# A change to a kernel

A Trainium2 kernel in raw Bass. Each change is traced through the code before it is run; then its result is given, and at the end why.

## The inputs

From the reference program:

~~~python
D_MODEL = 1024
BATCH = 1
SEQ = 256
DEPTH = 2
D_MIX = D_MODEL
D_ATTN = D_MIX // 2
D_CONV = D_MIX - D_ATTN
N_HEADS = 4
QK_NOPE = 128
QK_ROPE = 64
V_HEAD = D_ATTN // N_HEADS
Q_LORA = 256
KV_LORA = 128
CONV_WIDTH = 3
D_IN = Q_LORA + KV_LORA + QK_ROPE + 3 * D_CONV
ROPE_BASE = 10000.0
Q_BLOCK = 128
D_FF = 2816
N_EXPERTS = 8
TOP_K = 2
D_FF_EXPERT = 3584
N_DENSE = (DEPTH + 1) // 2
N_MOE = DEPTH // 2
RMS_EPS = 1e-6
LN_EPS = 1e-5
DEEPNORM_ALPHA = (2 * DEPTH) ** 0.25
DEEPNORM_BETA = (8 * DEPTH) ** -0.25
ADA_INIT_SCALE = 0.1
kernel_name = "hybrid_mla_shortconv_moe_deepnorm_adaln"
_drawn_inputs = setup_inputs
def setup_inputs(seed: int = 0) -> dict:
    key = jax.random.key(seed)
    ks = iter(jax.random.split(key, 32))
    nrm = lambda shape, std: jax.random.normal(next(ks), shape, jnp.float32) * std
    gain = lambda shape: 1.0 + nrm(shape, 0.01)
    L = DEPTH
    x = nrm((BATCH, SEQ, D_MODEL), 1.0)
    c = nrm((BATCH, D_MODEL), 1.0)
    positions = (jnp.arange(SEQ, dtype=jnp.int32)[None, :]
                 + jax.random.randint(next(ks), (BATCH, 1), 0, 1024, dtype=jnp.int32))
    b_ada = nrm((L, 6, D_MODEL), 0.01)
    b_ada = b_ada.at[:, 2].add(1.0).at[:, 5].add(1.0).reshape(L, 6 * D_MODEL)
    return {
        "x": x,
        "c": c,
        "positions": positions,
        "w_in": nrm((L, D_MODEL, D_IN), D_MODEL ** -0.5),
        "q_norm_g": gain((L, Q_LORA)),
        "kv_norm_g": gain((L, KV_LORA)),
        "w_uq": nrm((L, Q_LORA, N_HEADS * (QK_NOPE + QK_ROPE)), Q_LORA ** -0.5),
        "w_ukv": nrm((L, KV_LORA, N_HEADS * (QK_NOPE + V_HEAD)), KV_LORA ** -0.5),
        "conv_w": nrm((L, CONV_WIDTH, D_CONV), CONV_WIDTH ** -0.5),
        "mix_norm_g": gain((L, D_MIX)),
        "w_o": nrm((L, D_MIX, D_MODEL), D_MIX ** -0.5 * DEEPNORM_BETA),
        "w_ada": nrm((L, D_MODEL, 6 * D_MODEL), D_MODEL ** -0.5 * ADA_INIT_SCALE),
        "b_ada": b_ada,
        "ln1_g": gain((L, D_MODEL)),
        "ln1_b": nrm((L, D_MODEL), 0.01),
        "ln2_g": gain((L, D_MODEL)),
        "ln2_b": nrm((L, D_MODEL), 0.01),
        "ffn_w_gate": nrm((N_DENSE, D_MODEL, D_FF), D_MODEL ** -0.5),
        "ffn_w_up": nrm((N_DENSE, D_MODEL, D_FF), D_MODEL ** -0.5),
        "ffn_w_down": nrm((N_DENSE, D_FF, D_MODEL), D_FF ** -0.5 * DEEPNORM_BETA),
        "moe_router_w": nrm((N_MOE, D_MODEL, N_EXPERTS), D_MODEL ** -0.5),
        "moe_router_b": nrm((N_MOE, N_EXPERTS), 0.01),
        "moe_w_gate": nrm((N_MOE, N_EXPERTS, D_MODEL, D_FF_EXPERT), D_MODEL ** -0.5),
        "moe_w_up": nrm((N_MOE, N_EXPERTS, D_MODEL, D_FF_EXPERT), D_MODEL ** -0.5),
        "moe_w_down": nrm((N_MOE, N_EXPERTS, D_FF_EXPERT, D_MODEL), D_FF_EXPERT ** -0.5 * DEEPNORM_BETA),
    }
def setup_inputs(seed=0):
    import zlib
    import numpy as np
    out = dict(_drawn_inputs(seed))
    spreads = {}
    factors = {'q_norm_g': 6.894,
     'kv_norm_g': 8.0,
     'mix_norm_g': 8.0,
     'ln1_g': 2.713,
     'ln2_g': 3.415,
     'moe_router_b': 31.567,
     'ln2_b': 2.863}
    for name, (base, spread) in spreads.items():
        noise = np.random.default_rng([zlib.crc32(name.encode()), seed]).standard_normal(out[name].shape)
        drawn = base * np.exp(spread * noise) if base else spread * noise
        out[name] = __import__('jax').numpy.asarray(drawn.astype(out[name].dtype))
    for name, factor in factors.items():
        out[name] = (out[name] * factor).astype(out[name].dtype)
    return out
~~~

## The kernel

This version passes the check below. Parts that the changes do not touch are left out, as marked.

~~~python
from contextlib import ExitStack
import numpy as np
import concourse.bass as bass
from concourse import mybir
F32 = mybir.dt.float32
F32R = mybir.dt.float32r
I32 = mybir.dt.int32
ALU = mybir.AluOpType
ACT = mybir.ActivationFunctionType
AX_X = mybir.AxisListType.X
P = 128
D = 1024
KC = D // P
T = 256
TT = T // P
L = 2
HEADS, NOPE, ROPE, VH = 4, 128, 64, 128
HALF = ROPE // 2
# ... lines 19 to 21 left out
CC = D_CONV // P
FF = 2816
FF_STEPS = FF // 256
E = 8
FE = 3584
E_STEPS = FE // 512
# ... lines 28 to 30 left out
ALPHA = float((2 * L) ** 0.25)
# ... lines 32 to 37 left out
UNIT = 1024
SRING = 4
HEAD = 4
SCATTER_BANKS = ((5, 6), (7, 2))
GATE_BANKS = (0, 7)
FF_UNITS = 6 * FF_STEPS
E_UNITS = 12 * E_STEPS
# ... lines 45 to 64 left out
        scale = 2.0 ** (bits - 1 - np.floor(np.log2(abs(rest))))
        part = float(np.floor(rest * scale) / scale)
# ... lines 67 to 70 left out
def ff_first_unit(s):
    return 0 if s == 0 else 4 + 6 * (s - 1)
def moe_first_unit(j):
    return 0 if j == 0 else 8 + 12 * (j - 1)
def trunk(nc, a, out):
    with ExitStack() as ctx:
        def sb(name, shape, dt=F32, stack=ctx):
            return stack.enter_context(nc.sbuf_tensor(name, shape, dt))
        sems = {}
        def sem(name):
            sems[name] = ctx.enter_context(nc.semaphore(name))
            return sems[name]
        ps = ctx.enter_context(nc.psum_tensor("ps", [P, 8, 512], F32))
# ... lines 84 to 87 left out
        x_sb = sb("x_sb", [P, TT, D])
        yv = sb("yv", [P, TT, D])
        h_t = sb("h_t", [P, KC, T])
        ln_g = sb("ln_g", [P, D])
        ln_b = sb("ln_b", [P, D])
        gate1 = sb("gate1", [P, D])
        gate2 = sb("gate2", [P, D])
# ... lines 95 to 100 stand in the diff
        before = sb("before", [P, P])
        slot_no = sb("slot_no", [P, P])
# ... lines 103 to 114 left out
        eps = sb("eps", [P, 3])
        stats = sb("stats", [P, TT, 2, 6])
        meanvar = sb("meanvar", [P, TT, 2])
        std = sb("std", [P, TT])
        rstd = sb("rstd", [P, TT])
# ... lines 120 to 123 left out
        grr = sb("grr", [P, 2, TT])
# ... lines 125 to 158 left out
        v_sb = sb("v_sb", [P, TT, HEADS * VH], stack=mix)
        gb_t = sb("gb_t", [P, CC, T], stack=mix)
# ... lines 161 to 165 left out
        rp_q = cv[:, :, :].rearrange("p k (t h r) -> p k t h r", t=TT, h=HEADS)
        p0 = zn[:, :, :].rearrange("p t n -> p (t n)")[:, 0:HEADS * P].rearrange("p (h s) -> p h s", h=HEADS)
# ... lines 168 to 174 stand in the diff
        h_lo = sb("h_lo", [P, KC, T], F32R, ff)
        sil = sb("sil", [P, 512], stack=ff)
        hid_hi = sb("hid_hi", [P, 512], F32R, ff)
        hid_lo = sb("hid_lo", [P, 512], F32R, ff)
        hid = h_t[:, 4:8, P:T]
# ... lines 180 to 191 left out
        unit_hi, unit_lo, unit_used = sem("unit_hi"), sem("unit_lo"), sem("unit_used")
        prm_loaded, x_loaded, ln_loaded, rt_loaded = (sem("prm_loaded"), sem("x_loaded"), sem("ln_loaded"),
# ... lines 194 to 198 left out
        xn_ready, fold_ready = sem("xn_ready"), sem("fold_ready")
        x_ready, xt_mm, ht_ready = sem("x_ready"), sem("xt_mm"), sem("ht_ready")
        ht2_ready, h_hi_ready, h_lo_ready = sem("ht2_ready"), sem("h_hi_ready"), sem("h_lo_ready")
# ... lines 202 to 215 left out
        attn_mm, attn_sq, attn_scaled, ya_mm = sem("attn_mm"), sem("attn_sq"), sem("attn_scaled"), sem("ya_mm")
        var_ready, std_ready = sem("var_ready"), sem("std_ready")
# ... lines 218 to 223 left out
        xg_mm, xg_ready, xg_hi_ready, xg_lo_ready = (sem("xg_mm"), sem("xg_ready"), sem("xg_hi_ready"),
# ... lines 225 to 230 stand in the diff
        def strip_src(l, n):
            vec, kh = n // 2, n % 2
            return a["w_ada"][l][kh * 512:(kh + 1) * 512, vec * D:(vec + 1) * D].rearrange("(c p) n -> p c n", p=P)
        def win_src(l, lo, hi):
            return a["w_in"][l][:, lo:hi].rearrange("(c p) n -> p c n", p=P)
# ... lines 236 to 246 left out
        for l in range(L):
# ... lines 248 to 259 left out
                load_ada(l, n)
# ... lines 261 to 267 stand in the diff
                        cols = slice(s * 256, (s + 1) * 256)
                        loads.append((("gu", s), [
                            (0, 2048, KC, a["ffn_w_gate"][0][:, cols].rearrange("(c p) n -> p c n", p=P)),
                            (2048, 4096, KC, a["ffn_w_up"][0][:, cols].rearrange("(c p) n -> p c n", p=P))],
                            (unit_used, ff_first_unit(s) + 4)))
# ... lines 273 to 289 left out
        def low_of(name):
            return low[place_of[name]][:, :]
# ... lines 292 to 300 left out
        for j in range(E_STEPS + 1):
            if j < E_STEPS:
# ... lines 303 to 308 stand in the diff
            base = PRM_AT[name] + l * dict(SMALL)[name] + k
# ... lines 310 to 312 left out
        def _(sp):
            sp.dma_start(c_col[:, :], a["c"].rearrange("a (k p) -> p (a k)", p=P),
                         allow_slow_non_contiguous=True).then_inc(c_loaded, 16)
            for n, (name, parts, _) in enumerate(loads):
# ... lines 317 to 319 left out
                for lo, hi, chunks, src in parts:
                    dst = raw[n % RING][:, lo:hi].rearrange("p (c n) -> p c n", c=chunks)
                    sp.dma_start(dst, src).then_inc(half_full[n] if n < EARLY and lo == 0 else slot_full[n % RING], 16)
                if name == ("ada", 0, 1):
                    for t in range(TT):
                        sp.dma_start(x_sb[:, t, :], a["x"][0, t * P:(t + 1) * P, :]).then_inc(x_loaded, 16)
# ... lines 326 to 381 left out
        def _(act):
            count = [0]
            def link(ins):
                count[0] += 1
                ins.then_inc(act_order, 1)
                act.wait_ge(act_order, count[0])
            def ada_init(k):
                if k >= 2:
                    act.wait_ge(bank7_full, bank7(("ada", (k - 2) // VECS, (k - 2) % VECS,
                                                   1 if (k - 2) % VECS in GATES else 0)) + 1)
                act.activation(ada_acc[:, k % 2, :], ada_bias[:, :], ACT.Copy, scale=ident[:, k:k + 1]).then_inc(ada_set, 1)
            def drain_ada(l, vec, part=0):
                use = bank7(("ada", l, vec, part))
                act.wait_ge(bank7_full, use + 1)
                if vec in GATES:
                    act.activation((gate1 if vec == 2 else gate2)[:, part * 512:(part + 1) * 512], ps[:, 7, :],
                                   ACT.Copy).then_inc(bank7_free, 1)
                else:
                    row = {0: 0, 1: 1, 3: 2, 4: 3}[vec]
                    one = vec in (1, 4)
                    act.activation(modc[:, l, row, :], ps[:, 7, 0:KC], ACT.Identity,
                                   bias=ones[:, 0:1] if one else eps[:, 2:3]).then_inc(bank7_free, 1)
# ... lines 404 to 428 stand in the diff
                for dst, src in ((ln_g, a[f"ln{k % 2 + 1}_g"]), (ln_b, a[f"ln{k % 2 + 1}_b"])):
                    act.dma_start(dst[:, :], src[k // 2:k // 2 + 1, :].to_broadcast([P, D])).then_inc(ln_loaded, 16)
            act.wait_ge(bias_zero, 1)
            act.dma_start(ada_bias[0:L * VECS, :], a["b_ada"].rearrange("l (v n) -> (l v) n", n=D)).then_inc(bias_loaded, 16)
# ... lines 433 to 447 left out
            act.wait_ge(bank7_full, bank7("params") + 1)
# ... lines 449 to 455 stand in the diff
                for t in range(TT):
                    act.wait_ge(za_mm, TT * l + t + 1)
                    act.activation(v_sb[:, t, 0:Q_LORA], ps[:, 4 + t, 0:Q_LORA], ACT.Square,
                                   accum_out=ssq[:, 0, t:t + 1])
                    act.activation(v_sb[:, t, Q_LORA:Q_LORA + KV_LORA], ps[:, 4 + t, Q_LORA:Q_LORA + KV_LORA], ACT.Square,
# ... lines 461 to 463 left out
                act.activation(rms[:, 1, :], ssq[:, 1, :], ACT.Sqrt, scale=1.0 / KV_LORA, bias=eps[:, 0:1]).then_inc(rms_ready, 1)
                act.wait_ge(zb_mm, l + 1)
                act.activation(gb_t[:, :, :].rearrange("p c t -> p (c t)"), ps[:, 0:2, :].rearrange("p b n -> p (b n)"),
                               ACT.Copy).then_inc(gb_ready, 1)
                ln_rows(2 * l)
                act.wait_ge(zc_mm, l + 1)
                act.activation(gc_t[:, :, :].rearrange("p c t -> p (c t)"), ps[:, 2:4, :].rearrange("p b n -> p (b n)"),
                               ACT.Copy).then_inc(gc_ready, 1)
# ... lines 472 to 502 left out
                for t in range(TT):
                    act.wait_ge(yc_mm, TT * l + t + 1)
                    for half, bank in enumerate(((0, 1), (3, 6))[t]):
                        e = act.activation(yv[:, t, half * 512:(half + 1) * 512], ps[:, bank, :], ACT.Copy,
                                           scale=grr[:, 0, t:t + 1])
# ... lines 508 to 513 left out
                act.activation(p_t0[:, :, 0:P], ps[:, 0, :].rearrange("p (h q) -> p h q", h=HEADS), ACT.Copy).then_inc(pt_ready, 1)
                act.wait_ge(pt_mm, 3 * l + 3)
                act.activation(p_t1[:, :, :], ps[:, 3, :].rearrange("p (h q) -> p h q", h=HEADS), ACT.Copy).then_inc(pt_ready, 1)
# ... lines 517 to 520 left out
                act.activation(sq[:, 2:4, :], ps[:, 4, :].rearrange("p (h q) -> p h q", h=2), ACT.Square).then_inc(attn_sq, 1)
# ... lines 522 to 528 stand in the diff
                if s >= 1:
                    act.wait_ge(hid_done, s)
                act.activation(sil[:, :], ps[:, 0, :], ACT.Silu).then_inc(silu_done, 1)
            def ff_hid(s):
                act.wait_ge(hid_done, s + 1)
                if s >= 1:
                    act.wait_ge(unit_used, ff_first_unit(s + 1))
                act.activation(hid_hi[:, :].rearrange("p (f n) -> p f n", f=4), hid, ACT.Copy).then_inc(hid_hi_ready, 1)
            def ff_unit(name, lo, u):
                if lo == 0:
                    wait_load(act, name)
                if u >= SRING:
                    act.wait_ge(unit_used, u - SRING + 1)
                act.activation(w_hi[:, u % SRING, :], slot_of(name)[:, lo:lo + UNIT], ACT.Copy).then_inc(unit_hi, 1)
            def drain_ff_ada(i):
                l, n = FF_ADA[i][1:]
# ... lines 545 to 557 stand in the diff
                        drain_ff_ada(s - 1)
                    u += 4
                if s >= 1:
                    for k in range(2):
                        ff_unit(("dn", s - 1), k * UNIT, u + k)
                if s == FF_STEPS:
                    ff_hid(s - 1)
                    drain_ff_ada(s - 1)
                if s < FF_STEPS:
# ... lines 567 to 575 stand in the diff
                    act.wait_ge(slot_full[moe_slot(m)], moe_full(i, m))
                act.wait_ge(unit_used, i * E_UNITS + (FF_UNITS + k - SRING + 1))
                act.activation(w_hi[:, (FF_UNITS + k) % SRING, :],
# ... lines 579 to 584 stand in the diff
                act.wait_ge(xg_mm, i + 1)
                for c in range(KC // 2):
                    e = act.activation(xg[:, c, :], ps[:, 5, c * P:(c + 1) * P], ACT.Identity,
                                       scale=modf[:, 3, 1, c:c + 1], bias=modf[:, 3, 0, c:c + 1])
                e.then_inc(xg_ready, 1)
                act.wait_ge(xg_ready, i + 1)
                act.activation(xg_hi[:, 0:KC // 2, :], xg[:, 0:KC // 2, :], ACT.Copy).then_inc(xg_hi_ready, 1)
            gathered(0)
            def item(i, head, tail):
# ... lines 594 to 617 left out
                act.wait_ge(unit_used, i * E_UNITS + (FF_UNITS + E_UNITS))
                for half in range(2):
                    act.activation(y_hi[half], ps[:, 3 + half, :].rearrange("p (f n) -> p f n", f=4), ACT.Copy).then_inc(y_ready, 1)
# ... lines 621 to 628 left out
            def overflow(r):
                with act.If(n_items > E + r):
                    item(E + r, False, False)
# ... lines 632 to 638 stand in the diff
            def link(ins):
                count[0] += 1
                ins.then_inc(dve_order, 1)
                dve.wait_ge(dve_order, count[0])
            def ada_part(l, n, first, last):
# ... lines 644 to 646 left out
                for c in range(first, last):
# ... lines 648 to 660 left out
                    ins = dve.scalar_tensor_tensor(acc, w[:, c, :], c_act[:, 4 * kh + c:4 * kh + c + 1], acc, ALU.mult, ALU.add)
                    if c < (2 if k < EARLY else 3):
                        link(ins)
                    else:
# ... lines 665 to 690 stand in the diff
                scale = modc[:, l, row + 1, :]
                dve.tensor_tensor(modf[:, v, 1, :], prm_col((v - 1) // 2, name + "_g", 0, KC), scale, ALU.mult)
# ... lines 693 to 715 stand in the diff
            for n in range(4):
                ada(0, n)
            def residual(k, t):
                dst = x_res[:, t, :] if k == 2 else x_sb[:, t, :]
                dve.wait_ge(xn_ready, TT * k + t + 1)
                dve.wait_ge(ln_loaded, 32 * (k + 1))
                if k == 2:
                    link(dve.scalar_tensor_tensor(dst, yv[:, t, :], ALPHA, ln_g[:, :], ALU.mult, ALU.mult))
                    dve.scalar_tensor_tensor(dst, ln_b[:, :], ALPHA, dst, ALU.mult, ALU.add).then_inc(x_ready, 1)
                else:
                    link(dve.tensor_tensor(dst, yv[:, t, :], ln_g[:, :], ALU.mult))
                    dve.tensor_tensor(dst, dst, ln_b[:, :], ALU.add).then_inc(x_ready, 1)
            def angle_table():
# ... lines 729 to 731 left out
                for t in range(TT):
                    for k in range(2):
                        ins = dve.tensor_scalar(ang[:, k, t, :], freq[:, :], pos_f[:, t:t + 1], None, ALU.mult)
# ... lines 735 to 744 left out
            def rotate(dst1, dst2, x1, x2, cos, sin, tmp):
                dve.tensor_tensor(tmp[0], x1, cos, ALU.mult)
                dve.tensor_tensor(tmp[1], x2, sin, ALU.mult)
                dve.tensor_tensor(tmp[2], x2, cos, ALU.mult)
# ... lines 749 to 757 stand in the diff
                for t in range(TT):
# ... lines 759 to 823 left out
                for t in range(TT):
# ... lines 825 to 827 left out
                    for h in range(HEADS):
                        ins = dve.tensor_scalar(p[:, h, :], p[:, h, :], rden[:, t, h:h + 1], None, ALU.mult)
                    ins.then_inc(prob_ready, 1)
# ... lines 831 to 834 left out
                for h in range(HEADS):
                    ins = dve.tensor_scalar(a_t[:, h, :], ps[:, 2 + 2 * (h // 2), (h % 2) * T:(h % 2 + 1) * T],
                                            prm_col(l, "mix_norm_g", h), None, ALU.mult)
                ins.then_inc(attn_scaled, 1)
# ... lines 839 to 841 left out
                dve.wait_ge(bank7_free, bank7(("ada", l, 2, 1)) + 1)
                for t in range(TT):
                    link(dve.tensor_tensor(yv[:, t, :], yv[:, t, :], gate1[:, :], ALU.mult))
# ... lines 845 to 861 stand in the diff
                                  w_hi[:, u % SRING, :].bitcast(F32), ALU.subtract).then_inc(unit_lo, 1)
# ... lines 863 to 866 left out
            def hidden_lo(n, value):
                dve.wait_ge(hid_hi_ready, n + 1)
# ... lines 869 to 881 stand in the diff
                        ada_part(*FF_ADA[s][1:], k, k + 1)
                    u += 4
                if s >= 1:
                    for k in range(2):
                        ff_unit(("dn", s - 1), k * UNIT, u + k)
                if s in (2, 3):
                    residual(0, s - 2)
                if s < FF_STEPS:
                    if s >= 1:
                        dve.wait_ge(hid_lo_ready, s)
# ... lines 892 to 908 stand in the diff
                dve.wait_ge(unit_hi, i * E_UNITS + (FF_UNITS + k + 1))
# ... lines 910 to 922 stand in the diff
                ins = dve.max(top[:, t, :], logit[:, t, :])
            link(ins)
            for t in range(TT):
                dve.tensor_scalar(expo[:, t, :], logit[:, t, :], top[:, t, 0:1], None, ALU.subtract).then_inc(rel_ready, 1) \
                    if t == TT - 1 else dve.tensor_scalar(expo[:, t, :], logit[:, t, :], top[:, t, 0:1], None, ALU.subtract)
                dve.tensor_scalar(above[:, t, :], logit[:, t, :], top[:, t, 1:2], None, ALU.is_gt)
                ins = dve.tensor_scalar(pads[:, 0, t, E:], logit[:, t, :], top[:, t, 1:2], None, ALU.is_equal)
# ... lines 930 to 937 left out
            for t in range(TT):
                ins = dve.scalar_tensor_tensor(chosen[:, t, :], pads[:, 1, t, E:], n_above[:, t:t + 1],
# ... lines 940 to 1088 left out
        def _(pe):
# ... lines 1090 to 1118 left out
                m.then_inc(bank7_full, 1)
            def warm(n, bank, l):
# ... lines 1121 to 1158 stand in the diff
                def channels(name, bank):
                    wait_load(pe, name)
# ... lines 1161 to 1262 left out
                for h in range(HEADS):
                    bank, o = 2 + 2 * (h // 2), (h % 2) * T
# ... lines 1265 to 1276 left out
                oa = slot_of(("oa", l)).rearrange("p (c n) -> p c n", c=4)
# ... lines 1278 to 1328 stand in the diff
                    ff_rows(s, 0, 0)
# ... lines 1330 to 1332 left out
                    ff_rows(s, 1, 1)
                else:
                    ff_ada(s - 1, 0)
# ... lines 1336 to 1353 stand in the diff
            pe.matmul(ps[:, 4, 64 + E:64 + 2 * E], ones[:, :], chosen[:, 0, :], start=False, stop=True)
# ... lines 1355 to 1366 left out
            def item(i, head, tail):
# ... lines 1368 to 1372 left out
                def rows(j, what, bank):
                    for k in range(4):
                        hi, lo = unit(moe_first_unit(j) + 4 * what + k)
# ... lines 1376 to 1462 left out
~~~

## The check

Each version is built for the chip and then run in the instruction-level simulator with its race detector on. The run must end, and the outputs must be finite and agree with the reference within bounds. A version can fail by a data race, a semaphore race, a deadlock, NaN or inf, wrong values, a read of memory that it has not written, or a refusal by the build. The simulator fills memory that was never written with NaN and refuses most reads of bytes that still belong to an earlier tile.

## Change 1, to the kernel above

~~~diff
--- before.py
+++ after.py
@@ -95,6 +95,7 @@
         ada_acc = sb("ada_acc", [P, 2, D])
         ada_bias = sb("ada_bias", [P, D])
         c_col = sb("c_col", [P, KC])
+        att_tmp = sb("att_tmp", [P, D])
         ident = sb("ident", [P, P])
         ones = sb("ones", [P, P])
         causal = sb("causal", [P, P])
@@ -168,7 +169,6 @@
         p1, cv_t, a_t = gb_t, gc_t, cv
         p_t0, p_t1 = qn_t, kn_t[:, :, 0:P]
         sq = h_t[:, 0:CC, :]
-        att_tmp = (v_sb[:, :, :].rearrange("p t n -> p (t n)"), gb_t[:, :, :].rearrange("p c t -> p (c t)"))
         ff = ExitStack()
         w_hi = sb("w_hi", [P, SRING, UNIT], F32R, ff)
         h_hi = sb("h_hi", [P, KC, T], F32R, ff)
@@ -225,6 +225,7 @@
                                                      sem("xg_lo_ready"))
         y_ready, y_lo_ready, scatter_mm, acc_ready = (sem("y_ready"), sem("y_lo_ready"), sem("scatter_mm"),
                                                       sem("acc_ready"))
+        ff_mm = sem("ff_mm")
         res_added, z_ready = sem("res_added"), sem("z_ready")
         xg2_ready, xg2_hi = sem("xg2_ready"), sem("xg2_hi")
         out_done = sem("out_done")
@@ -261,7 +262,7 @@
             load_pe(("oc", l), [(0, SLOT, 4, a["w_o"][l][512:1024, :].rearrange("(c p) n -> p c n", p=P))],
                     (yc_mm, TT * (l + 1)))
             load_pe(("oa", l), [(0, SLOT, 4, a["w_o"][l][0:512, :].rearrange("(c p) n -> p c n", p=P))],
-                    (ya_mm, TT * (l + 1)))
+                    (ya_mm, 2 * TT * (l + 1)))
             if l == 0:
                 for s in range(FF_STEPS + 1):
                     if s < FF_STEPS:
@@ -303,6 +304,16 @@
                 e_loads += [("g", j), ("u", j)]
             if j >= 1:
                 e_loads.append(("d", j - 1))
+        HT, HT2 = (0, 8, 20, 32), (0, 8, 12, 16)
+        ACT_C, DVE_C = (0, 1, 4, 5), (2, 3, 6, 7)
+        def chunk_ready(v, t, c):
+            if v >= 1 and t == 0:
+                return ht_ready, HT[v] + c + 1
+            if c in ACT_C:
+                return ht_ready, HT[v] + (8 if v else 4 * t) + ACT_C.index(c) + 1
+            return ht2_ready, HT2[v] + (0 if v else 4 * t) + DVE_C.index(c) + 1
+        def side(h, b):
+            return h[:, :, P:T].rearrange("p (a b c) t -> p a b c t", a=2, b=2)[:, :, b, :, :]
         def bank7(use):
             return BANK7.index(use)
         def prm_col(l, name, k=0, n=1):
@@ -404,25 +415,27 @@
                 k = l * VECS + vec
                 if part == (1 if vec in GATES else 0) and k + 2 < L * VECS:
                     ada_init(k + 2)
-            def modulate(v, l, row, last):
+            def modulate(v, l, row, last, t):
                 if v == 0:
                     act.wait_ge(bank7_free, bank7(last) + 1)
                     shift, scale = modc[:, l, row, :], modc[:, l, row + 1, :]
                 else:
                     act.wait_ge(fold_ready, v)
                     shift, scale = modf[:, v, 0, :], modf[:, v, 1, :]
-                for n, c0 in enumerate((0, 4)):
-                    act.wait_ge(xt_mm, KC * v + c0 + 2)
-                    for c in (c0, c0 + 1):
-                        act.activation(h_t[:, c, :], ps[:, c // 2, (c % 2) * T:(c % 2) * T + T], ACT.Identity,
-                                       scale=scale[:, c:c + 1], bias=shift[:, c:c + 1]).then_inc(ht_ready, 1)
-                    if v == 1:
-                        act.wait_ge(ht_ready, KC // 2 * v + 2 * n + 2)
-                        act.activation(h_hi[:, c0:c0 + 2, :], h_t[:, c0:c0 + 2, :], ACT.Copy).then_inc(h_hi_ready, 1)
-            def layer_std(k):
-                for t in range(TT):
-                    act.wait_ge(var_ready, TT * k + t + 1)
-                    act.activation(std[:, t:t + 1], meanvar[:, t, 1:2], ACT.Sqrt, bias=eps[:, 1:2]).then_inc(std_ready, 1)
+                tok = slice(t * P, (t + 1) * P)
+                for c in range(KC) if v >= 1 and t == 0 else ACT_C:
+                    act.wait_ge(xt_mm, TT * KC * v + KC * t + c + 1)
+                    act.activation(h_t[:, c, tok], ps[:, c // 2, (c % 2) * T + t * P:(c % 2) * T + (t + 1) * P], ACT.Identity,
+                                   scale=scale[:, c:c + 1], bias=shift[:, c:c + 1]).then_inc(ht_ready, 1)
+                if v == 1:
+                    act.wait_ge(ht_ready, HT[v] + (8 if t == 0 else 12))
+                    if t == 0:
+                        act.activation(h_hi[:, :, tok], h_t[:, :, tok], ACT.Copy).then_inc(h_hi_ready, 1)
+                    else:
+                        act.activation(side(h_hi, 0), side(h_t, 0), ACT.Copy).then_inc(h_hi_ready, 1)
+            def layer_std(k, t):
+                act.wait_ge(var_ready, TT * k + t + 1)
+                act.activation(std[:, t:t + 1], meanvar[:, t, 1:2], ACT.Sqrt, bias=eps[:, 1:2]).then_inc(std_ready, 1)
             def ln_rows(k):
                 if k >= 1:
                     act.wait_ge(x_ready, TT * k)
@@ -449,7 +462,14 @@
             act.activation(prm[:, :], ps[:, 7, 0:PRM], ACT.Copy).then_inc(bank7_free, 1)
             drain_ada(0, 1)
             def mixer(l):
-                modulate(2 * l, l, 0, ("ada", l, 1, 0))
+                if l == 0:
+                    modulate(0, 0, 0, ("ada", 0, 1, 0), 0)
+                    modulate(0, 0, 0, ("ada", 0, 1, 0), 1)
+                else:
+                    layer_std(1, 0)
+                    modulate(2, 1, 0, None, 0)
+                    layer_std(1, 1)
+                    modulate(2, 1, 0, None, 1)
                 if l == 0:
                     act.wait_ge(angles, 1)
                     act.activation(trig[:, :, :, :], ang[:, :, :, :], ACT.Sin).then_inc(trig_ready, 1)
@@ -522,7 +542,6 @@
                 act.wait_ge(bank7_full, bank7(("ssq_attn", l)) + 1)
                 act.activation(gstd[:, 1, :], ps[:, 7, 0:TT], ACT.Sqrt, scale=1.0 / 512,
                                bias=eps[:, 0:1]).then_inc(bank7_free, 1)
-                layer_std(2 * l)
             mixer(0)
             def ff_silu(s):
                 act.wait_ge(unit_used, ff_first_unit(s) + 4)
@@ -545,13 +564,18 @@
                 if n % 2:
                     for part in range(2 if n // 2 in GATES else 1):
                         drain_ada(l, n // 2, part)
-            ff_unit(("gu", 0), 0, 0)
-            modulate(1, 0, 2, None)
+            for k in range(4):
+                ff_unit(("gu", 0), k * UNIT, k)
+            layer_std(0, 0)
+            modulate(1, 0, 2, None, 0)
+            layer_std(0, 1)
+            modulate(1, 0, 2, None, 1)
             for s in range(FF_STEPS + 1):
                 u = ff_first_unit(s)
                 if s < FF_STEPS:
-                    for k in range(1 if s == 0 else 0, 4):
-                        ff_unit(("gu", s), k * UNIT, u + k)
+                    for k in range(4):
+                        if s >= 1:
+                            ff_unit(("gu", s), k * UNIT, u + k)
                         if s >= 1 and k == 2:
                             ff_hid(s - 1)
                     if s >= 1:
@@ -567,9 +591,7 @@
                     ff_silu(s)
                 if s == 4:
                     ln_rows(1)
-            layer_std(1)
             mixer(1)
-            modulate(3, 1, 2, None)
             def moe_hi(i, k):
                 m = k // 4
                 if k % 4 == 0:
@@ -579,6 +601,10 @@
                                raw[moe_slot(m)][:, (k % 4) * UNIT:(k % 4 + 1) * UNIT], ACT.Copy).then_inc(unit_hi, 1)
             for k in range(HEAD):
                 moe_hi(0, k)
+            layer_std(2, 0)
+            modulate(3, 1, 2, None, 0)
+            layer_std(2, 1)
+            modulate(3, 1, 2, None, 1)
             act.wait_ge(rel_ready, 1)
             act.activation(expo[:, :, :], expo[:, :, :], ACT.Exp).then_inc(expo_ready, 1)
             def gathered(i):
@@ -632,7 +658,8 @@
                     if r + 1 < OVER:
                         overflow(r + 1)
             overflow(0)
-            layer_std(3)
+            layer_std(3, 0)
+            layer_std(3, 1)
         @block.vector
         def _(dve):
             count = [0]
@@ -665,26 +692,29 @@
                         ins.then_inc(ada_summed, 1)
             def ada(l, n):
                 ada_part(l, n, 0, 4)
-            def modulate(v, l, row, last):
+            def modulate(v, l, row, last, t):
                 if v == 0:
                     dve.wait_ge(bank7_free, bank7(last) + 1)
                     shift, scale = modc[:, l, row, :], modc[:, l, row + 1, :]
                 else:
                     shift, scale = modf[:, v, 0, :], modf[:, v, 1, :]
-                for n, c0 in enumerate((2, 6)):
-                    dve.wait_ge(xt_mm, KC * v + c0 + 2)
-                    for c in (c0, c0 + 1):
-                        dve.tensor_scalar(h_t[:, c, :], ps[:, c // 2, (c % 2) * T:(c % 2) * T + T],
-                                          scale[:, c:c + 1], shift[:, c:c + 1], ALU.mult,
-                                          ALU.add).then_inc(ht2_ready, 1)
-                    if v == 1:
-                        dve.wait_ge(ht2_ready, KC // 2 * v + 2 * n + 2)
-                        link(dve.tensor_copy(h_hi[:, c0:c0 + 2, :], h_t[:, c0:c0 + 2, :]))
-                        for c1 in (c0, c0 - 2):
-                            if c1 == c0 - 2:
-                                dve.wait_ge(h_hi_ready, n + 1)
-                            dve.tensor_tensor(h_lo[:, c1:c1 + 2, :], h_t[:, c1:c1 + 2, :],
-                                              h_hi[:, c1:c1 + 2, :].bitcast(F32), ALU.subtract).then_inc(h_lo_ready, 1)
+                tok = slice(t * P, (t + 1) * P)
+                for c in DVE_C:
+                    dve.wait_ge(xt_mm, TT * KC * v + KC * t + c + 1)
+                    dve.tensor_scalar(h_t[:, c, tok], ps[:, c // 2, (c % 2) * T + t * P:(c % 2) * T + (t + 1) * P],
+                                      scale[:, c:c + 1], shift[:, c:c + 1], ALU.mult, ALU.add).then_inc(ht2_ready, 1)
+                if v == 1:
+                    dve.wait_ge(ht2_ready, HT2[v] + 4)
+                    link(dve.tensor_copy(side(h_hi, 1), side(h_t, 1)))
+                    for b in (1, 0):
+                        if b == 0:
+                            dve.wait_ge(h_hi_ready, 2)
+                        dve.tensor_tensor(side(h_lo, b), side(h_t, b), side(h_hi, b).bitcast(F32),
+                                          ALU.subtract).then_inc(h_lo_ready, 1)
+            def first_lo():
+                dve.wait_ge(h_hi_ready, 1)
+                dve.tensor_tensor(h_lo[:, :, 0:P], h_t[:, :, 0:P], h_hi[:, :, 0:P].bitcast(F32),
+                                  ALU.subtract).then_inc(h_lo_ready, 1)
             def fold(v):
                 l, row, name = v // 2, 2 * (v % 2), ("ln1", "ln2")[(v - 1) % 2]
                 dve.wait_ge(bank7_free, bank7(("ada", l, (1, 4)[v % 2], 0)) + 1)
@@ -693,23 +723,19 @@
                 link(dve.tensor_tensor(modf[:, v, 0, :], prm_col((v - 1) // 2, name + "_b", 0, KC), scale, ALU.mult))
                 dve.tensor_tensor(modf[:, v, 0, :], modf[:, v, 0, :], modc[:, l, row, :], ALU.add).then_inc(fold_ready, 1)
                 dve.wait_ge(fold_ready, v)
-            def layer_norm(k, gated):
-                for t in range(TT):
-                    y = yv[:, t, :]
-                    gated(t)
-                    if k == 1:
-                        link(dve.scalar_tensor_tensor(y, x_sb[:, t, :], ALPHA, y, ALU.mult, ALU.add))
-                    for half in range(2):
-                        ins = dve.bn_stats(stats[:, t, half, :], yv[:, t, half * 512:(half + 1) * 512])
-                    link(ins)
-                    dve.bn_aggr(meanvar[:, t, :], stats[:, t, :, :]).then_inc(var_ready, 1)
-                for t in range(TT):
-                    y = yv[:, t, :]
-                    dve.wait_ge(var_ready, TT * k + t + 1)
-                    dve.wait_ge(std_ready, TT * k + t + 1)
-                    link(dve.reciprocal(rstd[:, t:t + 1], std[:, t:t + 1]))
-                    ins = dve.tensor_scalar(y, y, meanvar[:, t, 0:1], rstd[:, t:t + 1], ALU.subtract, ALU.mult)
-                    ins.then_inc(xn_ready, 1)
+            def layer_norm(k, t, gated):
+                for half in range(2):
+                    cols = slice(half * 512, (half + 1) * 512)
+                    gated(t, half, cols)
+                    ins = dve.bn_stats(stats[:, t, half, :], yv[:, t, cols])
+                link(ins)
+                dve.bn_aggr(meanvar[:, t, :], stats[:, t, :, :]).then_inc(var_ready, 1)
+            def normalise(k, t):
+                y = yv[:, t, :]
+                dve.wait_ge(var_ready, TT * k + t + 1)
+                dve.wait_ge(std_ready, TT * k + t + 1)
+                link(dve.reciprocal(rstd[:, t:t + 1], std[:, t:t + 1]))
+                dve.tensor_scalar(y, y, meanvar[:, t, 0:1], rstd[:, t:t + 1], ALU.subtract, ALU.mult).then_inc(xn_ready, 1)
             dve.memset(cu[:, :, 0:2], 0.0)
             dve.wait_ge(consts, 1)
             dve.wait_ge(c_ready, 1)
@@ -749,9 +775,10 @@
                 link(dve.tensor_tensor(tmp[3], x1, sin, ALU.mult))
                 dve.tensor_tensor(dst1, tmp[0], tmp[1], ALU.subtract)
                 return dve.tensor_tensor(dst2, tmp[2], tmp[3], ALU.add)
-            def mixer(l):
-                modulate(2 * l, l, 0, ("ada", l, 1, 0))
+            def mixer(l, between, behind):
                 if l == 0:
+                    modulate(0, 0, 0, ("ada", 0, 1, 0), 0)
+                    modulate(0, 0, 0, ("ada", 0, 1, 0), 1)
                     angle_table()
                 dve.wait_ge(rms_ready, l + 1)
                 link(dve.reciprocal(rrms[:, :, :], rms[:, :, :]))
@@ -845,17 +872,23 @@
                     link(dve.scalar_tensor_tensor(yv[:, t, :], x_sb[:, t, :], ALPHA, yv[:, t, :], ALU.mult, ALU.add))
                 dve.wait_ge(bank7_free, bank7(("ssq_attn", l)) + 1)
                 link(dve.reciprocal(grr[:, 1, :], gstd[:, 1, :]))
-                def gated(t):
-                    dve.wait_ge(ya_mm, TT * l + t + 1)
-                    b = (0, 5)[t]
-                    tmp = att_tmp[t]
-                    link(dve.scalar_tensor_tensor(tmp, ps[:, b:b + 2, :].rearrange("p b n -> p (b n)"),
-                                                  grr[:, 1, t:t + 1], gate1[:, :], ALU.mult, ALU.mult))
-                    link(dve.tensor_tensor(yv[:, t, :], yv[:, t, :], tmp, ALU.add))
+                def gated(t, half, cols):
+                    dve.wait_ge(ya_mm, 2 * TT * l + 2 * t + half + 1)
+                    link(dve.scalar_tensor_tensor(att_tmp[:, cols], ps[:, (0, 5)[t] + half, :], grr[:, 1, t:t + 1],
+                                                  gate1[:, cols], ALU.mult, ALU.mult))
+                    link(dve.tensor_tensor(yv[:, t, cols], yv[:, t, cols], att_tmp[:, cols], ALU.add))
                 fold(2 * l + 1)
-                layer_norm(2 * l, gated)
-            dve.wait_ge(x_loaded, 16 * TT)
-            mixer(0)
+                between(0)
+                between(1)
+                layer_norm(2 * l, 0, gated)
+                normalise(2 * l, 0)
+                between(2)
+                between(3)
+                layer_norm(2 * l, 1, gated)
+                if l == 0:
+                    first_lo()
+                normalise(2 * l, 1)
+                behind()
             def ff_unit(name, lo, u):
                 dve.wait_ge(unit_hi, u + 1)
                 dve.tensor_tensor(low_of(name)[:, lo:lo + UNIT], slot_of(name)[:, lo:lo + UNIT],
@@ -869,13 +902,13 @@
                 dve.tensor_tensor(hid_lo[:, :].rearrange("p (f n) -> p f n", f=4), value,
                                   hid_hi[:, :].bitcast(F32).rearrange("p (f n) -> p f n", f=4),
                                   ALU.subtract).then_inc(hid_lo_ready, 1)
-            ff_unit(("gu", 0), 0, 0)
-            modulate(1, 0, 2, None)
+            dve.wait_ge(x_loaded, 16 * TT)
+            mixer(0, lambda k: ff_unit(("gu", 0), k * UNIT, k), lambda: modulate(1, 0, 2, None, 1))
             for s in range(FF_STEPS + 1):
                 u = ff_first_unit(s)
                 if s < FF_STEPS:
                     for k in range(4):
-                        if u + k > 0:
+                        if s >= 1:
                             ff_unit(("gu", s), k * UNIT, u + k)
                         if s >= 1 and k == 2:
                             hidden_lo(s - 1, hid)
@@ -892,17 +925,21 @@
                     hidden(s)
                 else:
                     hidden_lo(s - 1, hid)
-            dve.wait_ge(unit_used, FF_UNITS)
             dve.wait_ge(bank7_free, bank7(("ada", 0, 5, 1)) + 1)
-            def gated_ff(t):
-                link(dve.tensor_tensor(yv[:, t, :], ps[:, 3 + 2 * t:5 + 2 * t, :].rearrange("p b n -> p (b n)"),
-                                       gate2[:, :], ALU.mult))
+            def gated_ff(t, half, cols):
+                if t == 1 and half == 1:
+                    dve.wait_ge(unit_used, FF_UNITS)
+                else:
+                    dve.wait_ge(ff_mm, 2 * t + half + 1)
+                link(dve.tensor_tensor(yv[:, t, cols], ps[:, 3 + 2 * t + half, :], gate2[:, cols], ALU.mult))
+                link(dve.scalar_tensor_tensor(yv[:, t, cols], x_sb[:, t, cols], ALPHA, yv[:, t, cols], ALU.mult, ALU.add))
             fold(2)
             dve.wait_ge(x_ready, TT)
-            layer_norm(1, gated_ff)
             dve.memset(cu[:, :, 0:2], 0.0)
-            mixer(1)
-            modulate(3, 1, 2, None)
+            for t in range(TT):
+                layer_norm(1, t, gated_ff)
+                normalise(1, t)
+            modulate(2, 1, 0, None, 1)
             def moe_lo(i, k):
                 m = k // 4
                 q = (FF_UNITS + k) % SRING
@@ -910,13 +947,12 @@
                 part = slice((k % 4) * UNIT, (k % 4 + 1) * UNIT)
                 dve.tensor_tensor(low[moe_slot(m)][:, part], raw[moe_slot(m)][:, part],
                                   w_hi[:, q, :].bitcast(F32), ALU.subtract).then_inc(unit_lo, 1)
+            mixer(1, lambda k: moe_lo(0, k), lambda: modulate(3, 1, 2, None, 1))
             for ap in (pads[:], cnt[:]):
                 dve.memset(ap, 0.0)
             dve.memset(place[:, :, ITEMS:], -1.0)
             dve.memset(share[:, :, ITEMS:], 0.0)
             dve.tensor_copy(e_no[:, :], slot_no[:, 0:E])
-            for k in range(HEAD):
-                moe_lo(0, k)
             dve.wait_ge(logit_mm, 1)
             link(dve.tensor_copy(logit[:, :, :], ps[:, 4, 0:TT * E].rearrange("p (t e) -> p t e", t=TT)))
             for t in range(TT):
@@ -1121,38 +1157,38 @@
                 pe.wait_ge(bank7_free, bank7(("ada", l, 2, 0)) + 1)
                 for _ in range(n):
                     pe.matmul(ps[:, bank, :], ident[:, :], gate1[:, 0:512], start=True, stop=True)
-            def turn_input(v):
+            def turn_input(v, t):
                 x = yv if v >= 1 else x_sb
                 if v >= 1:
-                    pe.wait_ge(xn_ready, TT * v)
+                    pe.wait_ge(xn_ready, TT * (v - 1) + t + 1)
                 else:
                     pe.wait_ge(x_loaded, 16 * TT)
                 for c in range(KC):
-                    for t in range(TT):
-                        o = (c % 2) * T + t * P
-                        m = pe.transpose(ps[:, c // 2, o:o + P], x[:, t, c * P:(c + 1) * P], ident[:, :])
-                    m.then_inc(xt_mm, 1)
+                    o = (c % 2) * T + t * P
+                    pe.transpose(ps[:, c // 2, o:o + P], x[:, t, c * P:(c + 1) * P], ident[:, :]).then_inc(xt_mm, 1)
             pe.wait_ge(consts, 1)
             pe.wait_ge(ident_ready, 1)
             ada(0, 0)
             use_bank7("params")
             pe.wait_ge(prm_loaded, 16 * PRM_LOADS)
             pe.transpose(ps[:, 7, 0:PRM], prm_rows[:, :], ident[0:PRM, 0:PRM]).then_inc(bank7_full, 1)
-            turn_input(0)
+            turn_input(0, 0)
+            turn_input(0, 1)
             for _ in range(4):
                 pe.matmul(ps[:, 4, :], ident[:, :], x_sb[:, 0, 0:512], start=True, stop=True)
             ada(0, 1)
             def mixer(l):
                 if l >= 1:
-                    warm(11, 2, 1)
-                    turn_input(2 * l)
+                    warm(2, 2, 1)
+                    turn_input(2, 0)
                 wait_load(pe, ("wa", l))
                 wa = slot_of(("wa", l))[:, 0:KC * ZA].rearrange("p (c n) -> p c n", c=KC)
-                order = (0, 2, 1, 3, 4, 6, 5, 7)
+                order = ((0, 2, 1, 3, 4, 6, 5, 7), range(KC))[l]
                 for t in range(TT):
                     for n, c in enumerate(order):
-                        if t == 0:
-                            pe.wait_ge(ht2_ready if c % 4 >= 2 else ht_ready, KC * l + n // 2 + 1)
+                        if l == 1 and t == 0 and n == 6:
+                            turn_input(2, 1)
+                        pe.wait_ge(*chunk_ready(2 * l, t, c))
                         m = pe.matmul(ps[:, 4 + t, 0:ZA], h_t[:, c, t * P:(t + 1) * P], wa[:, c, :],
                                       start=(n == 0), stop=(n == KC - 1))
                     m.then_inc(za_mm, 1)
@@ -1278,51 +1314,72 @@
                 for t in range(TT):
                     for half in range(2):
                         for c in range(4):
+                            if t == 1 and half == 1 and c == 2:
+                                turn_input(2 * l + 1, 0)
                             m = pe.matmul(ps[:, (0, 5)[t] + half, :], a_t[:, c, t * P:(t + 1) * P],
                                           oa[:, c, half * 512:(half + 1) * 512], start=(c == 0), stop=(c == 3))
-                    m.then_inc(ya_mm, 1)
+                        m.then_inc(ya_mm, 1)
             def three(o, x_hi, x_lo, hi, lo, first, last):
                 pe.matmul(o, x_lo, hi, start=first, stop=False, skip_group_check=True)
                 pe.matmul(o, x_hi, lo, start=False, stop=False, skip_group_check=True)
                 return pe.matmul(o, x_hi, hi, start=False, stop=last, skip_group_check=True)
             mixer(0)
-            warm(6, 4, 0)
-            turn_input(1)
-            warm(3, 4, 0)
-            def ff_rows(s, what, bank):
+            def ff_rows(s, what, bank, toks=((0, T),), release=True):
                 for k in range(2):
-                    if s == 0 and what == 0:
-                        pe.wait_ge(h_lo_ready, 2 * k + 2)
                     u = ff_first_unit(s) + 2 * what + k
                     pe.wait_ge(unit_lo, u + 1)
                     hi = w_hi[:, u % SRING, :].rearrange("p (c n) -> p c n", c=4)
                     at = (2 * what + k) * UNIT
                     lo = low_of(("gu", s))[:, at:at + UNIT].rearrange("p (c n) -> p c n", c=4)
-                    for f in range(2):
-                        for c in range(4):
-                            cc, cols = 4 * k + c, slice(f * P, (f + 1) * P)
-                            m = three(ps[:, bank, f * T:(f + 1) * T], hi[:, c, cols], lo[:, c, cols],
-                                      h_hi[:, cc, :], h_lo[:, cc, :], k == 0 and f == 0 and c == 0,
-                                      k == 1 and f == 1 and c == 3)
-                    m.then_inc(unit_used, 1)
+                    for b, e in toks:
+                        for f in range(2):
+                            for c in range(4):
+                                cc, cols = 4 * k + c, slice(f * P, (f + 1) * P)
+                                m = three(ps[:, bank, f * T + b:f * T + e], hi[:, c, cols], lo[:, c, cols],
+                                          h_hi[:, cc, b:e], h_lo[:, cc, b:e], b == 0 and k == 0 and f == 0 and c == 0,
+                                          e == T and k == 1 and f == 1 and c == 3)
+                    if release:
+                        m.then_inc(unit_used, 1)
             def ff_down(s):
                 pe.wait_ge(hid_lo_ready, s + 1)
-                for f in range(2):
-                    u = (ff_first_unit(s + 1) + 4 if s < FF_STEPS - 1 else FF_UNITS - 2) + f
+                last = s == FF_STEPS - 1
+                def part(f, t, half):
+                    u = (FF_UNITS - 2 if last else ff_first_unit(s + 1) + 4) + f
                     pe.wait_ge(unit_lo, u + 1)
+                    x = slice(f * T + t * P, f * T + (t + 1) * P)
+                    cols = slice(half * 512, (half + 1) * 512)
+                    return three(ps[:, 3 + 2 * t + half, :], hid_hi[:, x], hid_lo[:, x], w_hi[:, u % SRING, cols],
+                                 low_of(("dn", s))[:, f * UNIT + half * 512:f * UNIT + (half + 1) * 512],
+                                 s == 0 and f == 0, last and f == 1)
+                if last:
                     for t in range(TT):
-                        x = slice(f * T + t * P, f * T + (t + 1) * P)
                         for half in range(2):
-                            cols = slice(half * 512, (half + 1) * 512)
-                            m = three(ps[:, 3 + 2 * t + half, :], hid_hi[:, x], hid_lo[:, x], w_hi[:, u % SRING, cols],
-                                      low_of(("dn", s))[:, f * UNIT + half * 512:f * UNIT + (half + 1) * 512], s == 0 and f == 0, s == FF_STEPS - 1 and f == 1)
-                    m.then_inc(unit_used, 1)
+                            for f in range(2):
+                                m = part(f, t, half)
+                            if t == 1 and half == 1:
+                                m.then_inc(unit_used, 2)
+                            else:
+                                m.then_inc(ff_mm, 1)
+                else:
+                    for f in range(2):
+                        for t in range(TT):
+                            for half in range(2):
+                                m = part(f, t, half)
+                        m.then_inc(unit_used, 1)
             def ff_ada(i, part):
                 l, n = FF_ADA[i][1:]
                 if n % 2 and (part == 0 or n // 2 in GATES):
                     ada(l, n // 2, part)
             for s in range(FF_STEPS + 1):
-                if s < FF_STEPS:
+                if s == 0:
+                    pe.wait_ge(h_lo_ready, 1)
+                    ff_rows(0, 0, 0, ((0, P),), False)
+                    turn_input(1, 1)
+                    ff_rows(0, 1, 1, ((0, P),), False)
+                    pe.wait_ge(h_lo_ready, 3)
+                    ff_rows(0, 0, 0, ((P, T),))
+                    ff_rows(0, 1, 1, ((P, T),))
+                elif s < FF_STEPS:
                     if s >= 1:
                         ff_ada(s - 1, 0)
                         pe.wait_ge(silu_done, s)
@@ -1336,18 +1393,17 @@
                 if s >= 1:
                     ff_down(s - 1)
             mixer(1)
-            warm(6, 4, 1)
-            turn_input(3)
-            pe.wait_ge(ht_ready, 2 * KC)
-            pe.wait_ge(ht2_ready, 2 * KC)
             pe.wait_ge(rt_loaded, 32)
             for t in range(TT):
                 o = ps[:, 4, t * E:(t + 1) * E]
+                if t == 1:
+                    turn_input(3, 1)
                 for c in range(KC):
+                    pe.wait_ge(*chunk_ready(3, t, c))
                     pe.matmul(o, h_t[:, c, t * P:(t + 1) * P], router_w[:, c, :], start=(c == 0), stop=False)
                 m = pe.matmul(o, ones[0:1, :], router_b[:, :], start=False, stop=True)
             m.then_inc(logit_mm, 1)
-            warm(3, 3, 1)
+            warm(2, 3, 1)
             pe.wait_ge(chosen_ready, 1)
             pe.matmul(ps[:, 4, 64:64 + E], before[:, :], chosen[:, 0, :], start=True, stop=True)
             pe.matmul(ps[:, 4, 64 + E:64 + 2 * E], before[:, :], chosen[:, 1, :], start=True, stop=False)
~~~

### Trace

1. Hunks in order.
- `att_tmp` becomes its own `[P, D]` buffer (4 KiB per partition) and its aliases onto `v_sb`/`gb_t` go.
- New semaphore `ff_mm`; the `oa` release is now at `2 * TT * (l + 1)`.
- New helpers `HT`, `HT2`, `ACT_C`, `DVE_C`, `chunk_ready`, `side`.
- ACT `modulate` and `layer_std` work per token tile. Four `gu` units, and `moe_hi`, move ahead of the layer norms.
- DVE gets per-tile `modulate`, `first_lo`, split `layer_norm`/`normalise`, and `between`/`behind` callbacks.
- PE `turn_input(v, t)` increments `xt_mm` per chunk. `turn_input` now sits inside `ya`, `za`, the first FF step and the router. `ff_rows` gets token ranges, and the last `ff_down` is reordered.

2. Semaphore totals. `xt_mm` rises by 8 per (v, t), so the wait `TT*KC*v + KC*t + c + 1` is 1..8 for v=0 t=0, 9..16 for t=1, and 17 for v=1 t=0 c=0. PE order is v0t0, v0t1, v1t0, v1t1, v2t0, v2t1, v3t0, v3t1, which matches.
`ht_ready`: v=0 gives 4+4=8, v=1 gives 8+4=12 (next base 20), v=2 gives 12 (next base 32). `HT=(0,8,20,32)` agrees. `ht2_ready`: 8 for v=0, then 4 each, so `HT2=(0,8,12,16)` agrees.

3. `ya_mm`: four per layer. DVE waits `2*TT*l + 2*t + half + 1`, which is 1..4 for l=0 and 5..8 for l=1. The release at `2*TT*(l+1)` = 4, 8 closes.

4. Does `turn_input(1,0)` inside the last `ya` group deadlock? It waits `xn_ready` 1. That needs `ya_mm` 1 and 2, both already issued, and units 0 and 1, which ACT makes without a ring wait since u < 4. ACT `layer_std(0,0)` follows those units. No cycle. DVE has finished banks 0 and 1 of t=0 before `xn_ready` 1, so the transposes into banks 0..3 do not overwrite live attention output.

5. The last `ff_down`: `ff_mm` gets 1, 2, 3 for (t, half) = (0,0), (0,1), (1,0), and the fourth group gives `unit_used` +2. DVE waits `2*t+half+1` = 1, 2, 3, then `unit_used, FF_UNITS`. Each wait covers the bank read, 3..6. Closed.

6. `turn_input(2,0)` at l=1 waits `xn_ready` 3, after `gated_ff` read banks 3 and 4 for t=0. `za` t=0 goes to bank 4. `turn_input(2,1)` waits `xn_ready` 4, after banks 5 and 6 are read. It also follows `std_ready` from `layer_std(1,1)`, which ACT issues behind all eight t=0 reads of banks 0..3. ACT is strict FIFO, so those reads come first. Closed.

7. Within a single `turn_input`, which engine is in which bank? PE writes `ps[:, c // 2, o:o + P]` and signals after each c. Chunks 0 and 1 both lie in bank 0. The removed reader waited `xt_mm >= KC * v + c0 + 2`, so both chunks of a bank were written before either was read.
The new ACT reader waits `xt_mm >= 1` for c=0 at v=0, t=0 and reads bank 0 columns 0:128. PE goes straight on to c=1 and writes bank 0 columns 256:384. Nothing in `turn_input` makes PE wait for ACT.
For DVE the same holds with c=2 and c=3 in bank 1: a read at `xt_mm` 3 while the transpose of c=3 writes bank 1.

8. Could another wait close that? The v=0 reader first waits `bank7_free, bank7(last) + 1` for `("ada", 0, 1, 0)`. PE issues `ada(0, 1)` after both `turn_input(0, ·)`, so bank 7's use for it follows all sixteen transposes. At v=0 the readers therefore start after all the writes, and step 7's example at v=0 closes.
At v=1 the ACT wait is `fold_ready, v`, and `fold(1)` precedes `layer_norm(0, 0, ...)` on DVE, so that count is met before `xn_ready` 1. PE c=0 of `turn_input(1,0)` then raises `xt_mm` to 17, and ACT may read bank 0 while PE writes c=1 into bank 0, columns 256:384. No wait separates them.
The Trainium skill's PSUM page states that a TensorE write and a ScalarE access to one bank and quadrant at once raise `PSUM_COLLISION`, disjoint columns included. All four quadrants are in use on both sides. This pair is unordered.

9. The same hazard in the first FF step: after `turn_input(1,1)` PE issues `ff_rows(0, 1, 1, ((0, P),), False)`, writing bank 1, with only `unit_lo` 3 and 4 to wait for, which DVE makes in `between(2)` and `between(3)`. DVE's `modulate(1, 0, 2, None, 1)` meanwhile reads chunks 2 and 3 from bank 1, columns 128:256 and 384:512. No wait on `ht2_ready` or `h_lo_ready` 3 comes before that matmul. A second unordered pair in one bank.

10. Written bits in bank 0. `ff_rows(0, 0, 0, ((0, P),), False)` starts bank 0 and completes columns 0:128 and 256:384. `turn_input(1,1)` then transposes c=0 into 128:256 and c=1 into 384:512.
The later `ff_rows(0, 0, 0, ((P, T),))` has start = `b == 0 and ...`, false for b=128. Its f=1 part writes 384:512, where the c=1 transpose came last. The PSUM page reports that an fp32 transpose sets the bits of its outputs. The first f=1 matmul would then add onto the transposed activations rather than overwrite them.
Bank 1 is clean, because its start matmul comes after the transposes. So the gate rows of f=1, tokens 128..255, would hold a finite but wrong sum in step 0.

11. `h_lo_ready`: `first_lo` gives 1 and the two `side` parts give 2 and 3. PE waits 1, then 3. `h_hi_ready` 1 and 2 come from ACT. `side` b=1 selects chunks 2, 3, 6, 7, matching `DVE_C`. Closed.

12. `w_hi` is now written by ACT before PE finishes `ya`, which reads `a_t` (= `cv`). Whether the `mix` and `ff` stacks share bytes depends on lines left out, so nothing is concluded.

13. Weighing. The counts close and no cycle was found. Two faults remain. The first is unordered PE writes and ACT/DVE reads in one PSUM bank, beginning at the v=1 transposes, where the pairwise wait was dropped. The second is the missing clear of bank 0 columns 384:512, which corrupts values. The bank conflict is met earlier in execution and would stop the run under the race detector. If that detector compares only byte ranges, wrong values would be the result instead. The forecast is a data race by PSUM bank conflict.

Verdict before the run: it fails with a data race (chance of passing: 6 in 100).

### Result

The version failed with a data race.

~~~text
PsumBankConflict: PSUM bank conflict (core 0): Activation READ(ps) and the earlier PE WRITE(ps) both use PSUM bank 0, partitions 0-31, and nothing orders them: the earlier instruction is PE instruction #315 and engine Activation is only synchronized with PE instructions through #314.
Prior Instruction I-5585 :  PE Matmult out=[dt.float32@ps_set+256:[[4096, 128], [1, 128]]] in=[dt.float32@ident_set:[[128, 128], [1, 128]], dt.float32@yv_set+128:[[2048, 128], [1, 128]]] start_tensor_calc=True stop_tensor_calc=True is_transpose=True tile_size=(128, 128) tile_position=(0, 0)  update:S[xt_mm]++1
Current Instruction I-893 : ACT Activation wait:S[xt_mm]>=17 out=[dt.float32@h_t_set:[[2048, 128], [1, 128]]] in=[dt.float32@ps_set:[[4096, 128], [1, 128]], dt.float32@modf_set+16:[[64, 128], [1, 1]], dt.float32@modf_set+24:[[64, 128], [1, 1]], 0] func=ActivationFunctionType.Identity  update:S[ht_ready]++1
~~~

## Trying a fix

Step 8 found it: `xt_mm` reaches 17 on the c=0 transpose, so ACT I-893 reads bank 0 through #314 while PE #315, I-5585, writes c=1 at `ps_set+256`. Waits must cover both chunks of a bank. Steps 9 and 10 need a bank 1 wait and a second bit clear.

~~~diff
--- before.py
+++ after.py
@@ -425,5 +425,5 @@
                 tok = slice(t * P, (t + 1) * P)
                 for c in range(KC) if v >= 1 and t == 0 else ACT_C:
-                    act.wait_ge(xt_mm, TT * KC * v + KC * t + c + 1)
+                    act.wait_ge(xt_mm, TT * KC * v + KC * t + (c | 1) + 1)
                     act.activation(h_t[:, c, tok], ps[:, c // 2, (c % 2) * T + t * P:(c % 2) * T + (t + 1) * P], ACT.Identity,
                                    scale=scale[:, c:c + 1], bias=shift[:, c:c + 1]).then_inc(ht_ready, 1)
@@ -701,5 +701,5 @@
                 tok = slice(t * P, (t + 1) * P)
                 for c in DVE_C:
-                    dve.wait_ge(xt_mm, TT * KC * v + KC * t + c + 1)
+                    dve.wait_ge(xt_mm, TT * KC * v + KC * t + (c | 1) + 1)
                     dve.tensor_scalar(h_t[:, c, tok], ps[:, c // 2, (c % 2) * T + t * P:(c % 2) * T + (t + 1) * P],
                                       scale[:, c:c + 1], shift[:, c:c + 1], ALU.mult, ALU.add).then_inc(ht2_ready, 1)
@@ -1337,6 +1337,6 @@
                                 cc, cols = 4 * k + c, slice(f * P, (f + 1) * P)
                                 m = three(ps[:, bank, f * T + b:f * T + e], hi[:, c, cols], lo[:, c, cols],
-                                          h_hi[:, cc, b:e], h_lo[:, cc, b:e], b == 0 and k == 0 and f == 0 and c == 0,
-                                          e == T and k == 1 and f == 1 and c == 3)
+                                          h_hi[:, cc, b:e], h_lo[:, cc, b:e], k == 0 and f == 0 and c == 0,
+                                          k == 1 and f == 1 and c == 3)
                     if release:
                         m.then_inc(unit_used, 1)
@@ -1376,4 +1376,5 @@
                     ff_rows(0, 0, 0, ((0, P),), False)
                     turn_input(1, 1)
+                    pe.wait_ge(*chunk_ready(1, 1, 3))
                     ff_rows(0, 1, 1, ((0, P),), False)
                     pe.wait_ge(h_lo_ready, 3)
~~~

The first read of a bank now follows its odd chunk, on both engines. PE waits for `ht2_ready` 10 before bank 1; DVE raises it from transposes already issued, so no cycle appears. Each token pass opens and closes its own group, and its clear leaves the other half's data. The main risks are left-out lines: bytes that `h_hi` or `w_hi` may share with `a_t` during `ya`, and slot releases behind the early expert units. A pass is somewhat more likely than not. Chance of passing: 64 in 100.

The patched version failed with a data race.

~~~text
RaceCondition: Single-core race (core 0)
WRITE(cu) without proper synchronization with prior op READ(hid_lo) which is PE instruction #1752, but this WRITE is only synchronized with PE instructions through #1751.
Prior Instruction I-7200 :  PE Matmult wait:S[unit_lo]>=65 out=[dt.float32@ps_set+1536:[[4096, 128], [1, 512]]] in=[dt.float32r@w_hi_set:[[4096, 128], [1, 512]], dt.float32r@hid_lo_set:[[512, 128], [1, 128]]] start_tensor_calc=False stop_tensor_calc=False tile_size=(128, 128) tile_position=(0, 0) 
Current Instruction I-3327 : DVE Memset wait:S[x_ready]>=2 out=[dt.float32@cu_set:[[1032, 128], [258, 4], [1, 2]]] mode=Const constant=0 
~~~

### A second try, on top of the first

The run shows the first fault gone and another that it hid. `cu` shares bytes with `hid_lo`. DVE I-3327 is the second `dve.memset(cu[:, :, 0:2], 0.0)`, waiting only for `x_ready` 2. PE #1752, I-7200, is the opening matmul of the last `ff_down`: it waits for `unit_lo` 65, that is u = 64 = `FF_UNITS` - 2, and reads `hid_lo` into bank 3. DVE knows PE only through #1751. Before the change `dve.wait_ge(unit_used, FF_UNITS)` and the whole layer norm stood ahead of the memset. The change moved that wait into `gated_ff(1, 1, cols)` and put the memset in front of it. A repair can place the memset behind every read of `hid_lo`. After the loop over t that wait has passed, and `mixer(1)` still comes later, so no earlier wait need return.

~~~diff
--- before.py
+++ after.py
@@ -936,8 +936,8 @@
             fold(2)
             dve.wait_ge(x_ready, TT)
-            dve.memset(cu[:, :, 0:2], 0.0)
             for t in range(TT):
                 layer_norm(1, t, gated_ff)
                 normalise(1, t)
+            dve.memset(cu[:, :, 0:2], 0.0)
             modulate(2, 1, 0, None, 1)
             def moe_lo(i, k):
~~~

The last group raises `unit_used` to `FF_UNITS` behind all PE reads of `hid_lo` and `hid_hi`, and DVE waits for that before the moved memset. No count or byte total changes, and the memset still precedes `mixer(1)`. The first layer and the dense steps have run without a report; what remains is layer 1 and the expert head, where `moe_hi` and `moe_lo` run early beside buffers whose placement is left out. Chance of passing: 74 in 100.

The patched version passed the check.

The runs confirm that the conflict in bank 0 is gone and that the `cu` write was the remaining reported race; nothing was run on a chip. The patch cures both. It gives up reading a bank's even chunk before its odd one is written, PE's early start on bank 1, and clearing `cu` ahead of the norms. The bank 1 wait and the new group start and stop were never run alone, so neither is proven. The second try's "The first layer and the dense steps have run without a report" goes too far: the report it answers names PE #1752, which lies in the last dense step, and that run stopped before any output was compared.

## Why change 1 failed

Two engines may not be in one PSUM bank and quadrant unordered, even on disjoint bytes. Before the change the readers waited for `KC * v + c0 + 2`, with both chunks of a bank written, and PE was then in another bank.

The second fault is one of shared bytes: a buffer may be written only after the last read of whatever else lies there. `cu` and `hid_lo` share bytes, as the second run shows. The memset had no wait of its own for PE's reads of `hid_lo`; it relied on the `FF_UNITS` wait that stood ahead of the layer norm. `dve.wait_ge(x_ready, TT)` is no substitute, because DVE raises `x_ready` itself.

A chip is exposed too: the PSUM page measured TensorE writes against ScalarE reads in one bank and quadrant, disjoint columns included, as `PSUM_COLLISION` with mostly wrong data read, whenever the two overlap in time.

The trace in hindsight. The forecast was right. Step 8 decided it and names the message's pair. One step is false on its own: step 7's example "for c=0 at v=0, t=0" is no race, because the v=0 readers wait for bank 7's `("ada", 0, 1, 0)`, which PE issues after all sixteen transposes. The same holds for step 7's DVE example, "a read at `xt_mm` 3": at v=0 DVE waits for the same drain of bank 7. Step 8 corrects this.

Steps 9 and 10 name further faults, read from the code; no run reported either, and the patched version mends both. Step 12 rested on left-out lines and drew no conclusion.

The trace missed the `cu` memset, so step 13's "Two faults remain" is false: there was a third. Step 5 followed the moved `unit_used, FF_UNITS` wait for the bank reads that it covers, but not for what else had stood behind it. The pass of the patched version agrees with step 4's finding of no cycle.

To carry over. When a change makes a semaphore count finer, per chunk instead of per group, check whether the producer's next PSUM write falls in the bank and quadrant that the consumer is now allowed to read, disjoint columns included. Credit any coarser wait that already holds that reader back, as bank 7's did at v=0. When a change moves a wait into a later call, check every instruction that used to stand behind it, down to a memset of shared bytes.
